# A change to a kernel

A Trainium2 kernel in raw Bass. Each change is traced through the code before it is run; then its result is given, and at the end why.

## The inputs

From the reference program:

~~~python
D_MODEL = 1024
BATCH = 1
SEQ = 512
DEPTH = 2
HEAD_DIM = 64
D_RNN = D_MODEL // 2
H_RNN = D_RNN // HEAD_DIM
RNN_BLOCK = D_RNN // H_RNN
CONV_W = 4
RG_C = 8.0
H_FOX = (D_MODEL // 2) // HEAD_DIM
FOX_W = H_FOX * HEAD_DIM
H_SB = D_MODEL // HEAD_DIM
SB_W = H_SB * HEAD_DIM
D_FF = 11 * D_MODEL // 4
Q_BLOCK = 128
RMS_EPS = 1e-6
N_EVEN = (DEPTH + 1) // 2
N_ODD = DEPTH // 2
HY_IN = 2 * D_RNN + 3 * FOX_W + H_FOX
HY_MIX = D_RNN + FOX_W
DEPTH_2 = 1
GRID_W = 64
CTX_LEN = 256
CHUNK = 128
RET_HEADS = 4
RET_DK = 128
RET_DV = 128
ML_HEADS = 4
ML_DH = 128
RET_W = RET_HEADS * RET_DK
RET_VW = RET_HEADS * RET_DV
ML_W = ML_HEADS * ML_DH
N_ML_GATES = 4 * ML_HEADS
FFN_HIDDEN = -((-8 * D_MODEL) // (3 * 256)) * 256
ROPE_BASE = 10000.0
EPS = 1e-6
IN_WIDTHS = (RET_W, RET_W, RET_VW, RET_VW, ML_W, ML_W, ML_W, ML_W, N_ML_GATES, D_MODEL, D_MODEL)
IN_COLS = sum(IN_WIDTHS)
_drawn_inputs = setup_inputs
def setup_inputs(seed=0):
    out = dict(first_inputs(seed))
    for name, value in second_inputs(seed + 1).items():
        if name != "x":
            out[name + "_2"] = value
    return out
def setup_inputs(seed=0):
    import zlib
    import numpy as np
    out = dict(_drawn_inputs(seed))
    spreads = {}
    factors = {'rg_gate_b': 8.0,
     'fox_qk_norm': 4.487,
     'b_ada_2': 2.796,
     'norm1_gain_2': 7.507,
     'norm2_gain_2': 8.0,
     'final_gain_2': 2.834}
    for name, (base, spread) in spreads.items():
        noise = np.random.default_rng([zlib.crc32(name.encode()), seed]).standard_normal(out[name].shape)
        drawn = base * np.exp(spread * noise) if base else spread * noise
        out[name] = __import__('jax').numpy.asarray(drawn.astype(out[name].dtype))
    for name, factor in factors.items():
        out[name] = (out[name] * factor).astype(out[name].dtype)
    return out
~~~

## The kernel

This version passes the check below. Parts that the changes do not touch are left out, as marked.

~~~python
from contextlib import ExitStack
import numpy as np
import concourse.bass as bass
from concourse import mybir
P = 128
D, S, SC = 1024, 512, 256
KT = D // P
FF = 2816
FT = FF // P
UNIT = 2048
UC = 256
FOXH, SBH, HD = 8, 16, 64
NH = 4
TB = S // P
# ... lines 15 to 19 left out
_n = 0
for _name, _k in (("ffn0", 8), ("ffn1", 8), ("ffn2", 8), ("ffn3", 8), ("mix0", 8), ("mix1", 8), ("norm1", 8),
                  ("norm2", 8), ("final", 8), ("b_ada", 48), ("conv_w", 16), ("conv_b", 4), ("gate_b", 8),
                  ("soft", 12), ("qk", 2), ("fox_b", 1), ("ml_b", 2), ("cond", 16)):
# ... lines 24 to 30 stand in the diff
U_FFN = [0, 49, 83, 133, 209]
U_HY, U_HYO, U_SB, U_SBO, U_B2, U_B2O = 34, 45, 117, 129, 167, 205
N_UNITS = 243
class Tally:
    def __init__(self, sem):
        self.sem, self.n = sem, 0
    def up(self, k=1):
        self.n += k
        return self.sem, k
    def now(self):
        return self.sem, self.n
# ... lines 42 to 58 left out
def build(nc, A):
    ctx = ExitStack()
    with ctx:
# ... lines 62 to 69 left out
        XT = sb("XT", [P, KT, S])
        HH, HL = sb("HH", [P, KT, S], F32R), sb("HL", [P, KT, S], F32R)
# ... lines 72 to 75 left out
        IDENT, ONES = sb("IDENT", [P, P]), sb("ONES", [P, P])
        EPSC = sb("EPSC", [P, 1])
        SQT, SSACC, RINV = sb("SQT", [P, 2, S]), sb("SSACC", [P, S]), sb("RINV", [P, S])
        HT = sb("HT", [P, 2, S])
        SPT = sb("SPT", [P, 8, 12])
        MOD = sb("MOD", [P, 48, 2])
        CSC = sb("CSC", [P, 3, KT])
        QKG = sb("QKG", [P, 2])
        RCOL = sb("RCOL", [P, TB])
        CS = sb("CS", [P, 16])
        LGS = sb("LGS", [P, 20])
        NGC, GCP, WS = sb("NGC", [P, 8]), sb("GCP", [P, 8]), sb("WS", [P, 8, 2])
        CEX, TE = sb("CEX", [P, 4]), sb("TE", [P, 4])
        SIL, G = HT, SQT
# ... lines 90 to 102 left out
        lead = [("RQ", [P, 4, S], F32), ("MQ", [P, 4, S], F32), ("RK", [P, 4, S], F32), ("RV", [P, TB, 512], F32),
                ("MK", [P, 4, S], F32), ("MV", [P, TB, 512], F32), ("CRK", [P, 2, 512], F32),
                ("CRV", [P, 2, 512], F32), ("CMK", [P, 2, 512], F32), ("CMV", [P, 2, 512], F32)]
        b2 = layout("b2", lead + [("CT", [P, KT, SC], F32), ("HCH", [P, KT, SC], F32R), ("HCL", [P, KT, SC], F32R),
                                  ("ROPE", [P, 2, S], F32), ("SW", [P, 2, S], F32)])
        gr = layout("gr", lead + [("IG", [P, S + SC], F32), ("FG", [P, S + SC], F32)])
        rw = layout("rw", lead + [("CT", [P, KT, SC], F32), ("REL", [P, 896], F32), ("MX", [P, 896], F32), ("POS", [P, S], F32),
                                  ("QF", [P, 2, S], F32), ("SM", [P, TB, S], F32), ("KS", [P, 4, P], F32), ("ST", [P, 2, P], F32)])
        mw = layout("mw", lead + [("MO", [P, 4, S], F32), ("F", [P, S + SC], F32), ("GM", [P, S + SC], F32),
                                  ("AB", [P, S + SC], F32), ("SEL", [P, 8, P], F32), ("GCOL", [P, 6, 36], F32), ("ONE", [P, S], F32),
                                  ("MSK", [P, 2, P], F32), ("KS", [P, 2, 2, P], F32), ("QW", [P, 2, S], F32)])
        ml = layout("ml", lead[:2] + [("W0", [P, TB, S], F32), ("C0", [P, 4, S], F32)] + lead[4:6] + [("W1", [P, TB, S], F32), ("RG", [P, 4, S], F32)])
        po = layout("po", [("MH", [P, KT, S], F32R), ("YH", [P, KT, S], F32R), ("YL", [P, KT, S], F32R), ("ML", [P, KT, S], F32R),
                           ("CT", [P, KT, SC], F32), ("BG", [P, 8, S], F32)])
        def col(name, i=0, n=1, rows=P):
            c = VCOLS[name][0] + i
            return VEC[0:rows, c:c + n]
        def gain_of(name, t):
            return VEC[:, :].rearrange("p (n o) -> p n o", o=1)[:, t + VCOLS[name][0], :]
        def f32(ap):
# ... lines 123 to 129 stand in the diff
            "qk_sq", "qk_ss", "qk_rms", "qk_norm", "f_abs", "f_ln", "c_ready", "c_hi", "c_lo", "fx_const", "sb_const", "sb_sl", "sb_half", "sb_half_out",
            "fx_s", "fx_max", "fx_exp", "fx_p", "fx_t", "fx_pt", "fx_o",
            "sb_z", "sb_ln", "sb_tri", "sb_exp", "sb_o",
            "csq", "css_acc", "css_sum", "crms", "cht", "chh", "ch_ready", "rope_sw", "rope_done",
# ... lines 134 to 138 left out
        T["cond_ready"] = Tally(sem("cond_ready"))
# ... lines 140 to 152 left out
        def LA(m):
            return SPT[:, 6, m:m + 1]
        def LAN(m):
            return SPT[:, 6, 4 + m:5 + m]
        def SQC(t):
            return SQT[:, t % 2, 0:SC]
# ... lines 159 to 173 left out
        def _(sp):
            def load(slot, unit):
                sp.dma_start(RAW[slot][:, :], A["weights"][unit]).then_inc(raw_loaded[slot], 16)
            sp.dma_start(XT[:, :, :], A["x"]).then_inc(*T["x_upd"].up(16))
            load(0, 0)
            load(1, 1)
            with sp.Fori(0, (N_UNITS - 2) // 2) as i:
                for s in range(2):
                    sp.wait_ge(T["w_lo"].sem, 2 * i + s + 1)
                    load(s, 2 * i + s + 2)
            sp.wait_ge(T["w_lo"].sem, N_UNITS - 2)
            load((N_UNITS - 1) % 2, N_UNITS - 1)
            sp.wait_ge(T["ht_ready"].sem, 8 * (N_NORM["final"] - N_LATE) + 8)
            sp.dma_start(A["out"], XT[:, :, :]).then_inc(*T["out_stored"].up(16))
            sp.wait_ge(*T["out_stored"].now())
        @block.gpsimd
        def _(pool):
            def const(dst, src):
                pool.dma_start(dst, src).then_inc(*T["const_in"].up(16))
            def conditioning(f):
                def half(u, h):
                    pool.dma_start(ADAW[:, :], A["w_ada"][u, :, 1024 * h:1024 * h + 1024]).then_inc(*T["ada_in"].up(16))
                half(ADA_PER * f, 0)
                with pool.Fori(0, ADA_PER - 1) as i:
                    pool.wait_ge(T["ada_step"].sem, 16 * i + (16 * ADA_PER * f + 8))
                    half(i + ADA_PER * f, 1)
                    pool.wait_ge(T["ada_step"].sem, 16 * i + (16 * ADA_PER * f + 16))
                    half(i + (ADA_PER * f + 1), 0)
                pool.wait_ge(T["ada_step"].sem, 16 * ADA_PER * (f + 1) - 8)
                half(ADA_PER * (f + 1) - 1, 1)
            conditioning(0)
            pool.wait_ge(T["ada_mod"].sem, ADA_PER)
            pool.wait_ge(T["visit_done"].sem, U_HY)
            pool.memset(hy["UP"][:, :, 0:4], 0.0).then_inc(*T["up_clear"].up())
            const(hy["BD"][:, :, :], A["c_gates"])
            const(hy["B64"][:, :], A["c_b64"])
            const(hy["PT"][:, 1, 2, 0:P], A["c_causal"])
# ... lines 211 to 216 stand in the diff
            pool.wait_ge(T["visit_done"].sem, U_B2)
            const(b2["CT"][:, :, :], A["ctx"])
            const(b2["ROPE"][:, :, :], A["c_rope"])
            pool.wait_ge(T["rope_done"].sem, 8)
            pool.wait_ge(T["visit_done"].sem, U_B2 + V_RET)
            const(rw["REL"][:, :], A["c_rel"])
            const(rw["POS"][:, :], A["c_pos"])
            pool.wait_ge(T["rt_out"].sem, 4)
            const(mw["SEL"][:, :, :], A["c_sel_ml"])
            const(mw["MSK"][:, :, :], A["c_msk_ml"])
        @block.scalar
        def _(act):
            st, sm = T["act_step"], T["small"]
# ... lines 230 to 233 left out
            def split(u):
                if u < N_UNITS:
                    act.wait_ge(raw_loaded[u % 2], 16 * (u // 2 + 1))
                    split_hi(u % 2, u - 1 if u >= 2 else None)
            def split_at(base, per, i, off):
# ... lines 239 to 241 left out
                split_hi(u % 2, free if not isinstance(free, int) or free > 0 else None)
            def logs_table():
                act.preload_act_table_set("natural_log_exp_and_others")
            def root_inverse(dst, src, width):
                act.activation(dst, src, ACT.Ln, scale=1.0 / width, bias=EPSC[:, 0:1]).then_inc(*st.up())
                act.wait_ge(*st.now())
                return act.activation(dst, dst, ACT.Exp, scale=-0.5)
            def inverse(m):
                logs_table()
                act.wait_ge(T["ss_sum"].sem, m + 1)
                root_inverse(RINV[:, :], PS[:, 4, :], D).then_inc(*T["rms_ready"].up())
            def high_x(name, t):
                act.activation(HH[:, t, :], XT[:, t, :], ACT.Copy, scale=gain_of(name, t)).then_inc(*T["hh_ready"].up())
            def norm(m, shift=None):
# ... lines 256 to 258 left out
                for kt in range(KT):
                    act.wait_ge(T["ht_ready"].sem, 8 * (m - N_LATE) + kt + 1)
                    if shift is None:
                        ins = act.activation(HH[:, kt, :], HT[:, kt % 2, :], ACT.Copy)
# ... lines 263 to 269 stand in the diff
                    norm(m_, shift)
                def high_g(i):
                    act.wait_ge(T["g_mul"].sem, 22 * n + 2 * i + 2)
                    for m in range(2):
                        last = act.activation(GH[:, 2 * i + m, :], G[:, m, :], ACT.Copy)
                    last.then_inc(*T["gh_ready"].up())
                def pair(i, first):
                    split_at(u0, 2, i, 1)
# ... lines 278 to 283 stand in the diff
                        act.wait_ge(T["visit_done"].sem, 2 * i + v0 + 1)
                    for m in range(2):
                        if late:
                            act.wait_ge(T["a_ready"].sem, 2 * i + (22 * n + m + 1))
                        act.activation(SIL[:, m, :], SIL[:, m, :] if late else PS[:, m, :], ACT.Silu).then_inc(*T["silu_ready"].up())
                pair(0, True)
                with act.Fori(1, FFN_IN // 2) as i:
                    pair(i, False)
                high_g(FFN_IN // 2 - 1)
                residual(RES[f"ffn{n}"], u0 + FFN_IN, 3, n < 4, ("mix0", "ffn2", "mix1", None, None)[n])
            def residual(r, u0, chunks, loop, then=None):
                def group(i, j):
                    for c in range(chunks):
                        if not (isinstance(i, int) and u0 + chunks * (2 * i + j) + c + 1 >= N_UNITS):
                            split_at(u0, 2 * chunks, i, chunks * j + c + 1)
                    act.wait_ge(T["ss_acc"].sem, 4 * i + (8 * (r + 1) + 2 * j))
                    act.wait_ge(T["x_upd"].sem, 4 * i + (X0 + 8 * r + 2 * j + 2))
                    for m in range(2 * (then is not None)):
                        high_x(then, 4 * i + (2 * j + m))
                    for m in range(2):
                        act.activation(SQT[:, m, :], XT[:, 4 * i + 2 * j + m, :], ACT.Square).then_inc(*T["sq_ready"].up())
                if loop:
                    with act.Fori(0, 2) as i:
# ... lines 307 to 312 left out
            def feat(dst, i, b, func=ACT.Copy, scale=1.0):
                for m in range(2):
                    last = act.activation(dst[:, 2 * i + m, :], PS[:, b + m, :], func, scale=scale)
                return last
            def tok(dst, i, b, blocks=TB, scale=1.0):
                for t in range(0, blocks, 2):
                    last = act.activation(dst[:, t:t + 2, UC * i:UC * i + UC],
# ... lines 320 to 342 stand in the diff
                for m in range(4):
                    act.wait_ge(T["rg_mm"].sem, 4 * g + m + 1)
                    act.activation(dst[:, m, :], PS[:, m, :], ACT.Sigmoid, bias=col("gate_b", 4 * g + m)).then_inc(*T["rg_sig"].up())
            def squares(t0):
                act.wait_ge(T["evac"].sem, 4 if t0 < 4 else 6)
                for t in (t0, t0 + 1):
# ... lines 349 to 351 left out
                    act.activation(SQT[:, t % 2, :], src, ACT.Square).then_inc(*T["qk_sq"].up())
            def roots(t0):
                logs_table()
                for t in (t0, t0 + 1):
# ... lines 356 to 360 left out
                    root_inverse(HT[:, t % 2, :], PS[:, t % 2, :], HD).then_inc(*T["qk_rms"].up())
# ... lines 362 to 372 left out
            act.wait_ge(*T["rg_sig"].now())
            act.wait_ge(T["xc_ready"].sem, 4)
            for m in range(4):
                act.activation(hy["UP"][:, m, 0:S], hy["R"][:, m, :], ACT.Exp, scale=LA(m)).then_inc(*st.up())
            act.wait_ge(*st.now())
            for m in range(4):
                act.activation(hy["R"][:, m, :], hy["R"][:, m, :], ACT.Tanh, scale=LAN(m)).then_inc(*T["rg_at"].up())
# ... lines 380 to 398 left out
            act.activation(fa, fa, ACT.Exp, scale=-1.0).then_inc(*st.up())
            act.wait_ge(*st.now())
            act.activation(fa, fa, ACT.Ln, bias=1.0).then_inc(*T["f_ln"].up())
            act.wait_ge(T["const_in"].sem, 16 * 4)
# ... lines 403 to 433 left out
            act.wait_ge(T["const_in"].sem, 16 * 7)
            for n, name in enumerate(("TRI", "NONE", "MASK")):
                act.activation(sbm[name][:, :], sbm["W"][:, 0, P * n:P * n + P], ACT.Copy)
            act.activation(sbm["EYE"][:, :], IDENT[:, :], ACT.Copy).then_inc(*T["sb_const"].up())
            def sb_logs(h):
# ... lines 439 to 443 left out
                act.wait_ge(*st.now())
                act.activation(E, E, ACT.Exp, scale=-1.0).then_inc(*st.up())
                act.wait_ge(*st.now())
                act.activation(E, E, ACT.Ln, bias=1.0).then_inc(*T["sb_ln"].up())
            def sb_weights(h):
                act.wait_ge(T["sb_tri"].sem, h + 1)
                if h == 0:
                    act.wait_ge(*T["sb_const"].now())
                if h >= 2:
                    act.wait_ge(T["sb_o"].sem, h - 1)
                act.activation(sbm["W"][:, h % 2, :], zs(h)[:, 0:1280], ACT.Exp).then_inc(*T["sb_exp"].up())
# ... lines 455 to 480 left out
            def take(k):
                (name, i), b = B2_VISITS[k][1], bank(k)
                act.wait_ge(T["visit_done"].sem, U_B2 + k + 1)
                if name in ("rq", "rk"):
                    scale = P ** -0.5 if name == "rk" else 1.0
# ... lines 486 to 504 left out
                else:
                    kind, scale = B2_VISITS[k][0], P ** -0.5 if name in ("crk", "mk", "cmk") else 1.0
# ... lines 507 to 512 left out
            for k in range(V_RET):
                if k == 2:
                    act.wait_ge(T["const_in"].sem, 16 * 9)
                    act.wait_ge(T["ss_acc"].sem, 8 * (N_NORM["norm1"] + 1))
                    for t in range(KT):
                        if t >= 2:
                            act.wait_ge(T["css_acc"].sem, t - 1)
                        act.activation(SQC(t), b2["CT"][:, t, :], ACT.Square).then_inc(*T["csq"].up())
# ... lines 521 to 532 left out
            for h in range(NH):
                act.wait_ge(T["rt_e"].sem, h + 1)
                act.activation(rw["MX"][:, :], rw["MX"][:, :], ACT.Exp).then_inc(*T["rt_x"].up())
                if h:
                    retained(h - 1)
                act.activation(rw["QF"][:, 0, :], rw["POS"][:, :], ACT.Exp, scale=LGS[:, h:h + 1]).then_inc(*T["rt_qx"].up())
                act.activation(rw["QF"][:, 1, :], rw["POS"][:, :], ACT.Exp, scale=LGS[:, 12 + h:13 + h],
                               bias=LGS[:, 16 + h:17 + h]).then_inc(*T["rt_qx"].up())
# ... lines 541 to 543 left out
                act.activation(TE[:, 2:4], CEX[:, 2:4], ACT.Exp, scale=LGS[:, 4 + h:5 + h]).then_inc(*T["rt_ce"].up())
# ... lines 545 to 550 left out
            act.activation(mw["AB"][0:36, :], mw["AB"][0:36, :], ACT.Exp, scale=-1.0).then_inc(*st.up())
            act.wait_ge(*st.now())
            act.activation(mw["AB"][0:36, :], mw["AB"][0:36, :], ACT.Ln, bias=1.0).then_inc(*T["ml_ln"].up())
# ... lines 554 to 558 left out
            act.activation(GCP[:, :], PS[:, 1, 0:8], ACT.Copy, scale=-1.0).then_inc(*T["ml_gc"].up())
            act.wait_ge(*T["ml_gc"].now())
            for k in range(2 * NH):
                r = 32 * (k % 2) + k // 2
                act.activation(WS[:, k, :], mw["GCOL"][:, 0:2, r], ACT.Exp, bias=NGC[:, k:k + 1]).then_inc(*T["ml_ws"].up())
# ... lines 564 to 570 left out
            for k in range(2 * NH):
# ... lines 572 to 584 left out
                act.activation(HT[:, d, :], PS[:, 3, :], ACT.Exp).then_inc(*T["ml_w"].up())
# ... lines 586 to 588 left out
            for t in range(0, 8, 2):
                srcs = [b2["RQ" if t < 4 else "MQ"][:, (t + m) % 4, :] for m in range(2)]
                for m in range(2):
# ... lines 592 to 594 left out
                    act.activation(SQT[:, m, :], srcs[m], ACT.Square).then_inc(*T["hn_sq"].up())
# ... lines 596 to 606 left out
            for i in range(2):
# ... lines 608 to 613 left out
                for m in range(4):
                    act.wait_ge(T["up_m"].sem, 4 * i + m + 1)
                    act.activation(po["MH"][:, 4 * i + m, :], SQT[:, m % 2, :], ACT.Copy).then_inc(*T["up_hi"].up())
# ... lines 617 to 619 left out
            ffn(4, lambda kt: MOD[:, 24 + kt, 0:1])
            norm(N_NORM["final"])
        @block.vector
        def _(dve):
            st, sm = T["dve_step"], T["small"]
# ... lines 625 to 627 left out
            def split(u):
                if u < N_UNITS:
                    split_lo(u % 2, u)
            def split_at(base, per, i, off):
                split_lo((base + off) % 2, per * i + (base + off))
            def step(ins):
                ins.then_inc(*st.up())
                dve.wait_ge(*st.now())
            def low_x(m, name, t):
                dve.wait_ge(T["hh_ready"].sem, t + (8 * m + 1))
                dve.scalar_tensor_tensor(HL[:, t, :], XT[:, t, :], gain_of(name, t), f32(HH[:, t, :]), ALU.mult, ALU.subtract)\
                    .then_inc(*T["h_ready"].up())
            def norm(m, gain, shift=None):
                dve.wait_ge(T["rms_ready"].sem, m + 1)
                final = m == N_NORM["final"]
                def scaled(kt):
                    dst = XT[:, kt, :] if final else HT[:, kt % 2, :]
                    if kt >= 2 and not final:
                        dve.wait_ge(T["h_ready"].sem, 8 * m + kt - 1)
                    dve.scalar_tensor_tensor(dst, XT[:, kt, :], gain(kt), RINV[:, :], ALU.mult, ALU.mult).then_inc(*T["ht_ready"].up())
                def low(kt):
                    dve.wait_ge(T["hh_ready"].sem, 8 * m + kt + 1)
                    if shift is None:
                        ins = dve.tensor_tensor(HL[:, kt, :], HT[:, kt % 2, :], f32(HH[:, kt, :]), ALU.subtract)
                    else:
                        ins = dve.scalar_tensor_tensor(HL[:, kt, :], HT[:, kt % 2, :], shift(kt), f32(HH[:, kt, :]), ALU.add, ALU.subtract)
                    ins.then_inc(*T["h_ready"].up())
                scaled(0)
                for kt in range(KT):
                    if kt + 1 < KT:
# ... lines 658 to 660 left out
            def sum_square(count, slot):
                dve.wait_ge(T["sq_ready"].sem, count + 1)
                dve.wait_ge(T["ss_acc"].sem, count)
                dve.tensor_tensor(SSACC[:, :], SSACC[:, :], SQT[:, slot, :], ALU.add).then_inc(*T["ss_acc"].up())
            def rms_columns():
                dve.wait_ge(T["rcol_mm"].sem, T["rcol_ready"].n + 1)
                dve.tensor_copy(RCOL[:, :], PS[:, 2 if T["rcol_ready"].n == 0 else 7, 0:TB]).then_inc(*T["rcol_ready"].up())
                dve.wait_ge(*T["rcol_ready"].now())
            def over_rms(dst, i, b, t0, blocks):
                for t in range(blocks):
# ... lines 671 to 684 stand in the diff
                            dve.wait_ge(T["ada_step"].sem, 16 * u + (2 * k + j - 1))
                            ins = dve.scalar_tensor_tensor(ACC[:, j, :], w, c, ACC[:, j, :], ALU.mult, ALU.add)
                        ins.then_inc(T["ada_step"].sem, 1)
            def modulation(i, base):
                dve.wait_ge(T["ada_mm"].sem, i + (base + 1))
# ... lines 690 to 696 stand in the diff
                    norm(m_, gain, shift)
                def scaled(i, first):
                    if first:
                        dve.wait_ge(T["rms_ready"].sem, m_ + 1)
                    if not first or n:
# ... lines 702 to 705 left out
                def gated(i):
                    if not isinstance(i, int) or 22 * n + 2 * i > 0:
# ... lines 708 to 716 left out
                    for m in range(2 * late):
                        dve.wait_ge(T["g_scaled"].sem, 2 * i + (22 * n + m + 1))
                        dve.tensor_tensor(G[:, m, :], G[:, m, :], SIL[:, m, :], ALU.mult).then_inc(*T["g_mul"].up())
# ... lines 720 to 746 stand in the diff
                cleared = st.n
                def group(i, j):
                    for c in range(chunks):
                        if not (isinstance(i, int) and u0 + chunks * (2 * i + j) + c + 1 >= N_UNITS):
                            split_at(u0, 2 * chunks, i, chunks * j + c + 1)
                    dve.wait_ge(T["visit_done"].sem, 2 * chunks * i + (u0 + chunks * (j + 1)))
                    for m in range(2):
                        t = 4 * i + 2 * j + m
                        dve.scalar_tensor_tensor(XT[:, t, :], PS[:, 4 + 2 * j + m, :], scale if isinstance(scale, float) else scale(t),
                                                 XT[:, t, :], ALU.mult, ALU.add).then_inc(*T["x_upd"].up())
# ... lines 757 to 759 left out
                    for m in range(2):
                        sum_square(4 * i + (8 * (r + 1) + 2 * j + m), m)
                if loop:
                    with dve.Fori(0, 2) as i:
                        group(i, 0)
                        group(i, 1)
                else:
                    for i in range(2):
                        group(i, 0)
# ... lines 769 to 803 stand in the diff
                split(U_HY + k + 1)
            def convolve(m):
                taps = [UP[:, m, 1 + j:1 + j + S] for j in range(4)]
                step(dve.tensor_scalar(XC[:, m, :], taps[0], col("conv_w", m), col("conv_b", m), ALU.mult, ALU.add))
                for j in range(1, 4):
                    ins = dve.scalar_tensor_tensor(XC[:, m, :], taps[j], col("conv_w", 4 * j + m), XC[:, m, :], ALU.mult, ALU.add)
# ... lines 810 to 812 left out
            def gain(m):
                dve.wait_ge(T["rg_at"].sem, m + 1)
                if m:
                    dve.wait_ge(*T["rg_b2"].now())
                step(dve.tensor_tensor(HT[:, 0, :], UP[:, m, 0:S], UP[:, m, 0:S], ALU.mult))
                dve.scalar_tensor_tensor(R[:, m, :], HT[:, 0, :], 1.0, R[:, m, :], ALU.add, ALU.mult).then_inc(*T["rg_b2"].up())
            def recur(m):
                dve.wait_ge(T["rg_sq"].sem, m + 1)
                step(dve.tensor_tensor(I[:, m, :], I[:, m, :], R[:, m, :], ALU.mult))
                step(dve.tensor_tensor_scan(XC[:, m, :], UP[:, m, 0:S], I[:, m, :], 0.0, ALU.mult, ALU.add))
                dve.tensor_tensor(XC[:, m, :], XC[:, m, :], hy["GT"][:, m, :], ALU.mult).then_inc(*T["y_f32"].up())
            def normed(t):
                dst = (hy["Q"] if t < 4 else hy["K"])[:, t % 4, :]
                dve.wait_ge(T["qk_rms"].sem, t + 1)
                dve.scalar_tensor_tensor(dst, dst, QKG[:, t // 4:t // 4 + 1], HT[:, t % 2, :], ALU.mult, ALU.mult).then_inc(*T["qk_norm"].up())
            def take(k):
# ... lines 829 to 832 left out
                elif name == "f":
                    last = dve.tensor_tensor(F0, PS[0:8, b, :], RINV[0:8, :], ALU.mult)
                else:
                    dst, o = (UP, 4) if name == "u" else (hy["GT" if name == "gate" else name.upper()], 0)
                    for m in range(2):
                        last = dve.tensor_tensor(dst[:, 2 * i + m, o:S + o], PS[:, b + m, :], RINV[:, :], ALU.mult)
# ... lines 839 to 887 left out
            step(dve.tensor_scalar(F0, F0, col("fox_b", rows=8), None, ALU.add))
# ... lines 889 to 897 left out
            dve.tensor_tensor_scan(C[0:8, :], F2, F0, 0.0, ALU.mult, ALU.add).then_inc(*T["c_ready"].up())
# ... lines 899 to 910 left out
            def fox_norm(h):
                dve.wait_ge(T["fx_exp"].sem, TB * (h + 1))
                sums = hy["ST"][:, h % 2, TB:2 * TB]
                step(dve.reciprocal(sums, sums))
# ... lines 915 to 920 left out
            for h in range(FOXH):
                fox_max(h)
                fox_norm(h)
                if h % 2:
# ... lines 925 to 930 stand in the diff
                ins = dve.scalar_tensor_tensor(CSC[:, k, :], MOD[:, lo:lo + 8, j], 1.0, col(g, 0, 8), ALU.add, ALU.mult)
                if k < 2:
# ... lines 933 to 939 stand in the diff
                    dve.wait_ge(T["visit_done"].sem, U_SB + k + 1)
                else:
                    dve.wait_ge(T["sb_half"].sem, k - 2)
                if name == "v":
                    last = over_rms(sbm["V"], i, 7 if b is None else b, 2 * s, 2)
                else:
                    last = dve.scalar_tensor_tensor(sbm[name.upper()][:, 2 * i + s, :], PS[:, 7 if b is None else b, :],
                                                    HD ** -0.5 if name == "q" else 1.0, RINV[:, :], ALU.mult, ALU.mult)
                if s:
                    last.then_inc(*T["evac"].up())
                elif b is None:
                    last.then_inc(*T["sb_half_out"].up())
            for k in range(3):
                split(U_SB + k + 1)
# ... lines 954 to 959 left out
            def sb_soft(h):
# ... lines 961 to 964 left out
                step(dve.scalar_tensor_tensor(E, zs(h)[:, 0:1280], 0.0, E, ALU.max, ALU.add))
# ... lines 966 to 970 left out
            for h in range(SBH):
                sb_soft(h)
                for k, s in sb_halves(h):
                    take_half(k, s)
                    if s == 0:
                        split(U_SB + k + 1)
# ... lines 977 to 980 left out
            ffn(3)
            norm(N_NORM["norm1"], lambda kt: CSC[:, 0, kt:kt + 1], lambda kt: MOD[:, kt, 0:1])
            def prepare(k):
                split(U_B2 + k + 1)
            prepare(0)
            for k in range(V_RET):
                if k == 2:
                    step(dve.memset(SSC, 0.0))
                    for t_ in range(KT):
                        dve.wait_ge(T["csq"].sem, t_ + 1)
                        dve.tensor_tensor(SSC, SSC, SQC(t_), ALU.add).then_inc(*T["css_acc"].up())
                        dve.wait_ge(*T["css_acc"].now())
                if k == 4:
                    dve.wait_ge(T["crms"].sem, 1)
                    for t_ in range(KT):
                        if t_ >= 2:
                            dve.wait_ge(T["ch_ready"].sem, t_ - 1)
                        dve.scalar_tensor_tensor(SQC(t_), b2["CT"][:, t_, :], CSC[:, 1, t_:t_ + 1], RINC, ALU.mult, ALU.mult).then_inc(*T["cht"].up())
                        dve.wait_ge(T["chh"].sem, t_ + 1)
# ... lines 1000 to 1002 left out
                if name in ("rq", "rk"):
                    dve.wait_ge(T["const_in"].sem, 16 * 9)
                    for m in range(2):
# ... lines 1006 to 1013 left out
                        dve.tensor_tensor(q, q, b2["SW"][:, 0, :], ALU.add).then_inc(*T["rope_done"].up())
                prepare(k + 1)
            dve.wait_ge(T["const_in"].sem, 16 * 11)
            dve.wait_ge(T["evac"].sem, ev(V_RET - 1))
            MX, SM, KS = rw["MX"], rw["SM"], rw["KS"]
            for h in range(NH):
# ... lines 1020 to 1022 left out
                dve.scalar_tensor_tensor(MX[:, :], rw["REL"][:, :], LGS[:, h:h + 1], MX[:, :], ALU.mult, ALU.min).then_inc(*T["rt_e"].up())
# ... lines 1024 to 1056 left out
            dve.tensor_tensor(F[0:36, :], F[0:36, :], GM[0:36, :], ALU.add).then_inc(*T["ml_rows"].up())
# ... lines 1058 to 1074 left out
            dve.wait_ge(T["const_in"].sem, 16 * 13)
            own_keys(0)
            own_keys(1)
            for h in range(NH):
                for d_ in range(2):
# ... lines 1080 to 1082 left out
                    dve.tensor_tensor(mw["QW"][:, d_, :], b2["MQ"][:, h, :], SQT[:, d_, :], ALU.mult).then_inc(*T["ml_qw"].up())
# ... lines 1084 to 1090 left out
                for d_ in range(2):
# ... lines 1092 to 1099 left out
                    else:
                        step(dve.tensor_tensor(den, PS[:, 4, :], den, ALU.mult))
                        dve.wait_ge(T["ml_h"].sem, k)
                        dve.tensor_tensor(b2["MQ"][:, h, :], SSACC[:, :], den, ALU.add).then_inc(*T["ml_h"].up())
# ... lines 1104 to 1106 left out
            for m in range(4):
                dve.wait_ge(*T["ml_h"].now())
                dve.tensor_tensor(b2["MQ"][:, m, :], b2["MQ"][:, m, :], mw["MO"][:, m, :], ALU.mult).then_inc(*T["hn_in"].up())
            for t_ in range(8):
                y = b2["RQ" if t_ < 4 else "MQ"][:, t_ % 4, :]
                dve.wait_ge(T["hn_rms"].sem, t_ + 1)
# ... lines 1113 to 1125 left out
            for i in range(2):
# ... lines 1127 to 1133 left out
                for m in range(4):
# ... lines 1135 to 1139 left out
                    dve.tensor_tensor(b, a, b, ALU.add).then_inc(*T["up_m"].up())
                    dve.wait_ge(*T["up_m"].now())
# ... lines 1142 to 1146 left out
            ffn(4, lambda kt: CSC[:, 2, kt:kt + 1], lambda kt: MOD[:, 24 + kt, 0:1], lambda t: MOD[:, 40 + t, 0:1])
            norm(N_NORM["final"], lambda kt: col("final", kt))
        @block.tensor
        def _(pe):
# ... lines 1151 to 1154 left out
            def tile(x, k, tokens):
                return x[k][:, 0:tokens] if isinstance(x, list) else x[:, k, 0:tokens]
            def feature_major(slot, xh, xl, banks, tokens=S, k0=0, n=KT, start=True, stop=True, width=UC, ready=None, m0=0):
# ... lines 1158 to 1166 left out
            def token_major(slot, xh, xl, b, blocks, t0=0):
                wh, wl = (w[slot][:, :].rearrange("p (k c) -> p k c", c=UC) for w in (WH, WL))
                for t in range(blocks):
                    out = PS[:, b + t // 2, UC * (t % 2):UC * (t % 2) + UC]
                    c = slice(P * (t0 + t), P * (t0 + t) + P)
                    for k in range(KT):
                        last = three(out, xh[:, k, c], xl[:, k, c], wh[:, k, :], wl[:, k, :], k == 0, k == KT - 1)
                return last
            def norm(m):
                pe.wait_ge(T["ss_acc"].sem, 8 * (m + 1))
                pe.matmul(PS[:, 4, :], ONES[:, :], SSACC[:, :], start=True, stop=True).then_inc(*T["ss_sum"].up())
            def rms_columns(b):
                for t in range(TB):
                    last = pe.matmul(PS[:, b, t:t + 1], RINV[:, P * t:P * t + P], IDENT[:, 0:1], start=True, stop=True)
                last.then_inc(*T["rcol_mm"].up())
            def ffn(n):
                m = N_NORM[FFN_NORM[n]]
                u0, late = U_FFN[n], m < N_LATE
                if not late:
                    norm(m)
                carries = n < N_ADA // ADA_PER
                def conditioning(i):
                    u = i + ADA_PER * n
                    pe.wait_ge(T["ada_step"].sem, 16 * i + (16 * ADA_PER * n + 16))
                    if not isinstance(i, int) or u > 0:
                        pe.wait_ge(T["ada_mod"].sem, u)
                    for m in range(2):
# ... lines 1194 to 1200 stand in the diff
                            pe.wait_ge(T["g_mul" if s else "a_ready" if late else "silu_ready"].sem, 2 * i + 22 * n)
                        feature_major((u0 + s) % 2, HH, HL, banks, ready=8 * m if first and s == 0 else None)\
# ... lines 1203 to 1215 stand in the diff
                    for c, n in enumerate(chunks):
                        u = u0 + len(chunks) * j + c
                        pe.wait_ge(T["w_lo"].sem, 2 * len(chunks) * i + (u + 1))
                        if g0 is not None:
                            pe.wait_ge(T["g_ready"].sem, g0 + sum(chunks[:c + 1]))
                        if c == 0:
                            pe.wait_ge(T["x_upd"].sem, 4 * i + (X0 + 8 * r + 2 * j - 2))
                        feature_major(u % 2, xh, xl, (4 + 2 * j, 5 + 2 * j), k0=sum(chunks[:c]), n=n, start=c == 0,
                                      stop=c == len(chunks) - 1).then_inc(*T["visit_done"].up())
                if loop:
                    with pe.Fori(0, 2) as i:
# ... lines 1227 to 1232 left out
            def project(u, kind, b, ready=None):
# ... lines 1234 to 1236 left out
                elif kind == "cgates":
                    last = feature_major(u % 2, b2["HCH"], b2["HCL"], (b, b + 1), tokens=SC)
                elif kind == "tok":
                    last = token_major(u % 2, HH, HL, b, TB)
# ... lines 1241 to 1247 stand in the diff
                    pe.wait_ge(T["evac"].sem, EV["hy"] + k - 1)
                project(U_HY + k, HY_VISITS[k][0], hy_bank(k), 8 * N_NORM["mix0"] if k == 0 else None)
            def gates(g):
                for m in range(4):
# ... lines 1252 to 1255 left out
            def head_sums(t0):
                for t in (t0, t0 + 1):
# ... lines 1258 to 1260 left out
                    pe.matmul(PS[:, t % 2, :], hy["B64"][:, :], SQT[:, t % 2, :], start=True, stop=True).then_inc(*T["qk_ss"].up())
# ... lines 1262 to 1267 left out
            pe.wait_ge(T["const_in"].sem, 16 * 4)
# ... lines 1269 to 1295 left out
            def values(out_bank, h, v, probs, widths):
                r = slice(64 * (h % 2), 64 * (h % 2) + 64)
                for j in range(TB):
                    last = pe.matmul(PS[r, out_bank, P * j:S], v[:, j, HD * h:HD * h + HD], probs(j), start=j == 0, stop=True,
# ... lines 1300 to 1399 left out
            for k in range(V_RET):
                if k == 4:
                    pe.wait_ge(T["css_acc"].sem, 8)
                    pe.wait_ge(T["evac"].sem, ev(2))
                    pe.matmul(PS[:, 4, 0:SC], ONES[:, :], SSC, start=True, stop=True).then_inc(*T["css_sum"].up())
# ... lines 1405 to 1443 left out
            pe.wait_ge(T["const_in"].sem, 16 * 13)
# ... lines 1445 to 1500 left out
            for p in range(4):
                visit(V_UP + p)
                for t in (2 * p, 2 * p + 1):
# ... lines 1504 to 1506 left out
                    pe.matmul(PS[:, t % 2, :], ONES[:, :], SQT[:, t % 2, :], start=True, stop=True).then_inc(*T["hn_ss"].up())
# ... lines 1508 to 1572 left out
def _pack(a):
# ... lines 1574 to 1576 left out
    ffn = [_ffn_units(g["ffn_w_in"][l, k], g["ffn_w_out"][l, k]) for l in range(2) for k in range(2)]
# ... lines 1578 to 1627 left out
def kernel(**inputs):
# ... lines 1629 to 1631 left out
    arrays, A = {}, {}
    for name, a in _pack(inputs).items():
        arrays["in_" + name] = a
        A[name] = nc.dram_tensor("in_" + name, a.shape, F32, kind="ExternalInput").ap()
    A["out"] = nc.dram_tensor("out_t", (P, KT, S), F32, kind="ExternalOutput").ap()
# ... lines 1637 to 1639 left out
~~~

## The check

Each version is built for the chip and then run in the instruction-level simulator with its race detector on. The run must end, and the outputs must be finite and agree with the reference within bounds. A version can fail by a data race, a semaphore race, a deadlock, NaN or inf, wrong values, a read of memory that it has not written, or a refusal by the build. The simulator fills memory that was never written with NaN and refuses most reads of bytes that still belong to an earlier tile. The race detector takes semaphore waits and drains, with what follows from them, as order. Queue order serves between TensorE's matmuls and transposes, except in the row-tile case below; on another engine it does not order a compute instruction's write after an earlier compute instruction's read, whatever the distance. It also counts as data races, when nothing orders them, two engines on one PSUM bank and 32-partition quadrant, reads included; two matmuls from different row tiles of one tiling mode into one bank and quadrant; and two Pool instructions in which different Q7 cores both read or both write the same 16 partitions, the cores being counted from each operand's start partition. A wait on an engine's compute instruction covers its earlier compute instructions. Most reads of SBUF or PSUM bytes last written under another tensor's name are refused, padding included.

## Change 1, to the kernel above

~~~diff
--- before.py
+++ after.py
@@ -24,7 +24,7 @@
     VCOLS[_name] = (_n, _k)
     _n += _k
 NVEC = _n
-N_ADA, ADA_PER = 24, 12
+N_ADA, ADA_PER = 24, 8
 FFN_IN, FFN_OUT = 22, 12
 FFN_UNITS = FFN_IN + FFN_OUT
 FFN_CHUNKS = (8, 8, 6)
@@ -123,7 +123,7 @@
             return ap.bitcast(F32)
         raw_loaded = [sem(f"raw_loaded{s}") for s in range(2)]
         T = {n: Tally(sem(n)) for n in (
-            "vec_in", "x_upd", "const_in", "ada_in", "ada_step", "ada_mm", "ada_mod", "mod_ready", "small", "act_step", "dve_step", "pool_step",
+            "vec_in", "small_in", "x_upd", "const_in", "ada_in", "ada_step", "ada_mm", "ada_mod", "mod_ready", "small", "act_step", "dve_step", "pool_step",
             "w_hi", "w_lo", "visit_done", "evac", "sq_ready", "ss_acc", "ss_sum", "rms_ready", "ht_ready", "hh_ready",
             "h_ready", "rcol_mm", "rcol_ready", "a_ready", "silu_ready", "g_scaled", "g_mul", "gelu_ready", "gh_ready", "g_ready", "out_stored",
             "xc_ready", "rg_mm", "rg_sig", "rg_at", "rg_b2", "rg_sq", "y_f32", "y_hi", "y_ready", "up_clear",
@@ -211,6 +211,8 @@
             const(hy["PT"][:, 1, 0:2, :], A["c_sel_fox"])
             pool.wait_ge(T["visit_done"].sem, U_FFN[1])
             conditioning(1)
+            conditioning(2)
+            pool.wait_ge(T["ada_mod"].sem, N_ADA)
             pool.wait_ge(T["visit_done"].sem, U_SB)
             for n, (name, src) in enumerate((("TRI", "c_tri"), ("NONE", "c_negones"), ("MASK", "c_strict"))):
                 const(sbm["W"][:, 0, P * n:P * n + P], A[src])
@@ -263,7 +265,7 @@
                     else:
                         ins = act.activation(HH[:, kt, :], HT[:, kt % 2, :], ACT.Identity, bias=shift(kt))
                     ins.then_inc(*T["hh_ready"].up())
-            def ffn(n, shift=None):
+            def ffn(n, shift=None, lead=None):
                 u0, v0, m_ = U_FFN[n], U_FFN[n], N_NORM[FFN_NORM[n]]
                 late = m_ < N_LATE
                 if not late:
@@ -278,6 +280,8 @@
                     if not first:
                         high_g(i - 1)
                     elif late:
+                        if lead:
+                            lead()
                         inverse(m_)
                     split_at(u0, 2, i, 2)
                     if not late:
@@ -320,23 +324,27 @@
                                           PS[:, b + t // 2, :].rearrange("p (t c) -> p t c", t=2), ACT.Copy, scale=scale)
                 return last
             act.dma_start(VEC[:, :], A["vec"]).then_inc(*T["vec_in"].up(16))
-            act.dma_start(IDENT[:, :], A["c_ident"]).then_inc(*T["vec_in"].up(16))
-            act.dma_start(ONES[:, :], A["c_ones"]).then_inc(*T["vec_in"].up(16))
-            act.dma_start(CEX[:, :], A["c_cex"]).then_inc(*T["vec_in"].up(16))
-            act.wait_ge(*T["vec_in"].now())
+            for dst, name in ((IDENT, "c_ident"), (ONES, "c_ones"), (CEX, "c_cex")):
+                act.dma_start(dst[:, :], A[name]).then_inc(*T["small_in"].up(16))
+            act.wait_ge(T["vec_in"].sem, 16)
             act.activation(CS[:, :], col("cond", 0, 16), ACT.Silu).then_inc(*T["cond_ready"].up())
-            act.wait_ge(sm.sem, 1)
-            act.activation(SPT[:, 1, :], SPT[:, 0, :], ACT.Exp, scale=-1.0).then_inc(*sm.up())
-            act.wait_ge(sm.sem, 3)
-            act.activation(SPT[:, 3, :], SPT[:, 2, :], ACT.Ln).then_inc(*sm.up())
             act.wait_ge(T["x_upd"].sem, X0)
             for t in range(KT):
-                if t >= 2:
-                    act.wait_ge(T["ss_acc"].sem, t - 1)
                 high_x("ffn0", t)
-                act.activation(SQT[:, t % 2, :], XT[:, t, :], ACT.Square).then_inc(*T["sq_ready"].up())
-            split(0)
-            ffn(0)
+                if t == 1:
+                    split(0)
+            def start_sums():
+                for t in range(KT):
+                    if t >= 2:
+                        act.wait_ge(T["ss_acc"].sem, t - 1)
+                    act.activation(SQT[:, t % 2, :], XT[:, t, :], ACT.Square).then_inc(*T["sq_ready"].up())
+                act.wait_ge(*T["small_in"].now())
+                logs_table()
+                act.wait_ge(sm.sem, 1)
+                act.activation(SPT[:, 1, :], SPT[:, 0, :], ACT.Exp, scale=-1.0).then_inc(*sm.up())
+                act.wait_ge(sm.sem, 3)
+                act.activation(SPT[:, 3, :], SPT[:, 2, :], ACT.Ln).then_inc(*sm.up())
+            ffn(0, lead=start_sums)
             def prepare(k):
                 split(U_HY + k + 1)
             def gate(g, dst):
@@ -671,14 +679,13 @@
                     last = dve.tensor_scalar(dst[:, t0 + t, UC * i:UC * i + UC], PS[:, b + t // 2, UC * (t % 2):UC * (t % 2) + UC],
                                              RCOL[:, t0 + t:t0 + t + 1], None, ALU.mult)
                 return last
-            def conditioning(u, first=False):
-                for k in range(KT):
-                    if k % 4 == 0:
-                        dve.wait_ge(T["ada_in"].sem, 32 * u + 4 * k + 16)
+            def conditioning(u, h):
+                dve.wait_ge(T["ada_in"].sem, 32 * u + 16 * h + 16)
+                for k in range(4 * h, 4 * h + 4):
                     for j in range(2):
                         w, c = ADAW[:, UC * (k % 4):UC * (k % 4) + UC], CS[:, 2 * k + j:2 * k + j + 1]
                         if k == 0:
-                            if not first:
+                            if not isinstance(u, int) or u > 0:
                                 dve.wait_ge(T["ada_mm"].sem, u)
                             ins = dve.tensor_scalar(ACC[:, j, :], w, c, None, ALU.mult)
                         else:
@@ -690,7 +697,7 @@
                 for m in range(2):
                     ins = dve.tensor_copy(MOD[:, 2 * i + (2 * base + m), :], PS[:, 7, 2 * m:2 * m + 2])
                 ins.then_inc(T["ada_mod"].sem, 1)
-            def ffn(n, gain=None, shift=None, scale=0.5):
+            def ffn(n, gain=None, shift=None, scale=0.5, lead=None):
                 u0, m_ = U_FFN[n], N_NORM[FFN_NORM[n]]
                 late = m_ < N_LATE
                 if not late:
@@ -720,27 +727,30 @@
                     dve.wait_ge(T["gh_ready"].sem, i + 11 * n + 1)
                     for m in range(2):
                         dve.tensor_tensor(GL[:, 2 * i + m, :], G[:, m, :], f32(GH[:, 2 * i + m, :]), ALU.subtract).then_inc(*T["g_ready"].up())
-                def pair(i, first):
+                def pair(i, first, carry):
                     split_at(u0, 2, i, 1)
                     if not first:
                         gated(i - 1)
+                    elif lead:
+                        lead()
+                    if carry:
+                        if not first:
+                            modulation(i - 1, ADA_PER * n)
+                        conditioning(i + ADA_PER * n, 0)
                     split_at(u0, 2, i, 2)
                     if late:
                         scaled(i, first)
-                    if n < N_ADA // ADA_PER:
-                        if first:
-                            conditioning(ADA_PER * n, n == 0)
-                            modulation(0, ADA_PER * n)
-                            conditioning(ADA_PER * n + 1)
-                        else:
-                            modulation(i, ADA_PER * n)
-                            conditioning(i + (ADA_PER * n + 1))
-                pair(0, True)
-                with dve.Fori(1, FFN_IN // 2) as i:
-                    pair(i, False)
+                    if carry:
+                        conditioning(i + ADA_PER * n, 1)
+                carries = n < N_ADA // ADA_PER
+                pair(0, True, carries)
+                with dve.Fori(1, ADA_PER) as i:
+                    pair(i, False, carries)
+                if carries:
+                    modulation(ADA_PER - 1, ADA_PER * n)
+                with dve.Fori(ADA_PER, FFN_IN // 2) as i:
+                    pair(i, False, False)
                 gated(FFN_IN // 2 - 1)
-                if n < N_ADA // ADA_PER:
-                    modulation(ADA_PER - 1, ADA_PER * n)
                 residual(RES[f"ffn{n}"], u0 + FFN_IN, 3, n < 4, scale, ("mix0", "ffn2", "mix1", None, None)[n])
             def residual(r, u0, chunks, loop, scale, then=None):
                 dve.memset(SSACC[:, :], 0.0).then_inc(*st.up())
@@ -769,35 +779,39 @@
                         group(i, 1)
             step(dve.memset(EPSC[:, :], EPS))
             step(dve.memset(SSACC[:, :], 0.0))
-            dve.wait_ge(T["vec_in"].sem, 64)
-            dve.wait_ge(T["cond_ready"].sem, 1)
+            dve.wait_ge(T["vec_in"].sem, 16)
             Z = col("soft", 0, 12)
             a, e, u, l, d, t, la, sp = (SPT[:, k, :] for k in range(8))
             dve.scalar_tensor_tensor(a, Z, -1.0, Z, ALU.mult, ALU.max).then_inc(*sm.up())
-            dve.wait_ge(sm.sem, 2)
-            sm.n = 2
-            dve.tensor_scalar(u, e, 1.0, None, ALU.add).then_inc(*sm.up())
-            dve.wait_ge(sm.sem, 4)
-            step(dve.tensor_scalar(d, u, -1.0, 1e-7, ALU.add, ALU.max))
-            step(dve.reciprocal(d, d))
-            step(dve.tensor_tensor(l, l, e, ALU.mult))
-            step(dve.tensor_tensor(l, l, d, ALU.mult))
-            step(dve.scalar_tensor_tensor(t, u, 1.0, e, ALU.is_equal, ALU.mult))
-            step(dve.tensor_tensor(l, l, t, ALU.add))
-            step(dve.tensor_scalar(t, Z, -1.0, 0.0, ALU.mult, ALU.max))
-            step(dve.tensor_tensor(sp, t, l, ALU.add))
-            step(dve.tensor_scalar(SPT[:, 6, 0:4], SPT[:, 7, 0:4], -8.0, None, ALU.mult))
-            step(dve.tensor_scalar(SPT[:, 6, 4:8], SPT[:, 7, 0:4], 8.0, None, ALU.mult))
-            step(dve.tensor_scalar(LGS[:, 0:8], SPT[:, 7, 4:12], -1.0, None, ALU.mult))
-            step(dve.tensor_copy(LGS[:, 8:16], SPT[:, 7, 4:12]))
-            step(dve.tensor_scalar(LGS[:, 16:20], SPT[:, 7, 8:12], -(S + 1.0), None, ALU.mult))
-            step(dve.tensor_scalar(QKG[:, 0:1], col("qk", 0), HD ** -0.5, None, ALU.mult))
-            step(dve.tensor_copy(QKG[:, 1:2], col("qk", 1)))
             for t_ in range(KT):
                 low_x(N_NORM["ffn0"], "ffn0", t_)
-                sum_square(t_, t_ % 2)
-            split(0)
-            ffn(0)
+                if t_ == 1:
+                    split(0)
+            def start_sums():
+                for t_ in range(KT):
+                    sum_square(t_, t_ % 2)
+                dve.wait_ge(T["small_in"].sem, 48)
+                dve.wait_ge(T["cond_ready"].sem, 1)
+                dve.wait_ge(sm.sem, 2)
+                sm.n = 2
+                dve.tensor_scalar(u, e, 1.0, None, ALU.add).then_inc(*sm.up())
+                dve.wait_ge(sm.sem, 4)
+                step(dve.tensor_scalar(d, u, -1.0, 1e-7, ALU.add, ALU.max))
+                step(dve.reciprocal(d, d))
+                step(dve.tensor_tensor(l, l, e, ALU.mult))
+                step(dve.tensor_tensor(l, l, d, ALU.mult))
+                step(dve.scalar_tensor_tensor(t, u, 1.0, e, ALU.is_equal, ALU.mult))
+                step(dve.tensor_tensor(l, l, t, ALU.add))
+                step(dve.tensor_scalar(t, Z, -1.0, 0.0, ALU.mult, ALU.max))
+                step(dve.tensor_tensor(sp, t, l, ALU.add))
+                step(dve.tensor_scalar(SPT[:, 6, 0:4], SPT[:, 7, 0:4], -8.0, None, ALU.mult))
+                step(dve.tensor_scalar(SPT[:, 6, 4:8], SPT[:, 7, 0:4], 8.0, None, ALU.mult))
+                step(dve.tensor_scalar(LGS[:, 0:8], SPT[:, 7, 4:12], -1.0, None, ALU.mult))
+                step(dve.tensor_copy(LGS[:, 8:16], SPT[:, 7, 4:12]))
+                step(dve.tensor_scalar(LGS[:, 16:20], SPT[:, 7, 8:12], -(S + 1.0), None, ALU.mult))
+                step(dve.tensor_scalar(QKG[:, 0:1], col("qk", 0), HD ** -0.5, None, ALU.mult))
+                step(dve.tensor_copy(QKG[:, 1:2], col("qk", 1)))
+            ffn(0, lead=start_sums)
             XC, R, I, UP = hy["XC"], hy["R"], hy["I"], hy["UP"]
             F1, F2, F0, C = hy["PT"][0:8, 0, 0, :], hy["PT"][0:8, 0, 1, :], hy["PT"][0:8, 0, 2, :], hy["PT"][:, 0, 3, :]
             def prepare(k):
@@ -925,6 +939,8 @@
                     out_low(5 + h // 2, HY_YH[4 + h // 2], HY_YL[4 + h // 2], PS[:, 6 + h // 2 % 2, :])
             residual(RES["hy"], U_HYO, 1, True, 1.0, "ffn1")
             ffn(1)
+            ffn(2)
+            dve.wait_ge(T["ada_mod"].sem, N_ADA)
             for j in range(2):
                 step(dve.tensor_tensor(MOD[:, :, j], MOD[:, :, j], col("b_ada", 0, 48), ALU.add))
             for k, (g, lo, j) in enumerate((("norm1", 8, 0), ("norm1", 8, 1), ("norm2", 32, 0))):
@@ -933,7 +949,6 @@
                     step(ins)
             ins.then_inc(*T["mod_ready"].up())
             dve.wait_ge(*T["mod_ready"].now())
-            ffn(2)
             def take_half(k, s, b=None):
                 name, i = SB_VISITS[k][1]
                 if s or b is not None:
@@ -1194,7 +1209,7 @@
                         for j in range(2):
                             last = pe.matmul(PS[:, 7, 2 * m + j:2 * m + j + 1], ACC[:, j, P * m:P * m + P], ONES[:, 0:1], start=True, stop=True)
                     last.then_inc(T["ada_mm"].sem, 1)
-                def pair(i, first):
+                def pair(i, first, carry):
                     for s, banks in ((0, (0, 1)), (1, (2, 3))):
                         pe.wait_ge(T["w_lo"].sem, 2 * i + (u0 + s + 1))
                         if not first:
@@ -1203,13 +1218,13 @@
                             .then_inc(*T["visit_done"].up())
                         if late and first and s == 0:
                             norm(m)
-                        if carries and (s == 1 if first else s == 0):
-                            conditioning(i)
-                pair(0, True)
-                with pe.Fori(1, FFN_IN // 2) as i:
-                    pair(i, False)
-                if carries:
-                    conditioning(ADA_PER - 1)
+                    if carry:
+                        conditioning(i)
+                pair(0, True, carries)
+                with pe.Fori(1, ADA_PER) as i:
+                    pair(i, False, carries)
+                with pe.Fori(ADA_PER, FFN_IN // 2) as i:
+                    pair(i, False, False)
                 residual(RES[f"ffn{n}"], u0 + FFN_IN, FFN_CHUNKS, GH, GL, n < 4, 22 * n)
             def residual(r, u0, chunks, xh, xl, loop, g0=None):
                 def group(i, j):
@@ -1241,7 +1256,7 @@
                 else:
                     last = token_major(u % 2, b2["HCH"], b2["HCL"], b, 2)
                 last.then_inc(*T["visit_done"].up())
-            pe.wait_ge(*T["vec_in"].now())
+            pe.wait_ge(*T["small_in"].now())
             ffn(0)
             def visit(k):
                 if k >= 4:
~~~

### Trace

**Step 1: the hunks.**
- `ADA_PER` goes 12→8 and `N_ADA` stays 24, so three ffns carry conditioning.
- Semaphore `small_in` is new.
- Pool: `conditioning(2)` directly after `conditioning(1)`, then a wait on `ada_mod` 24.
- ACT: `ffn` gains `lead`. IDENT, ONES and CEX move to `small_in`; squares and the softplus part move into `start_sums`.
- DVE: `conditioning(u, h)` works on half units (ADAW, ACC, `ada_in`, `ada_step`, `ada_mm`). `pair` gets `carry`, with loops 1..7 and 8..10. `modulation` reads bank 7 and writes MOD.
- DVE start: sums and softplus move into `start_sums`.
- DVE later: `ffn(2)` moves before the `b_ada` addition, which now waits for `ada_mod` 24.
- PE: `conditioning(i)` ends each carrying pair, and PE first waits for `small_in`.

**Step 2: start-up inputs.** Is VEC ready for its readers? ACT waits for `vec_in` 16 before `col("cond")`, and DVE waits for 16 before `col("soft")`. One DMA now feeds that semaphore, so 16 means it landed. Three DMAs feed `small_in`. Its waits are ACT's `.now()`, DVE's 48 and PE's `.now()`, traced after the three `up(16)` calls, so 48: the full total. PE's ONES and IDENT are covered.

**Step 3: can the two leads block each other?**
- ACT issues high_x 0 and 1, `split(0)`, high_x 2..7, unit 1's split, then Square 0 and 1. Square 2 waits for `ss_acc` 1.
- DVE issues `a`, low_x 0..7 with its split after 1, unit 1's split, then `sum_square(0)`, which waits for `sq_ready` 1. Square 7 waits for `ss_acc` 6, given by sum 5. No cycle.
- For `small`, DVE's `a` gives 1, ACT Exp 2, DVE add 3, ACT Ln 4. The waits are 1, 2, 3, 4 in turn.
- EPSC is stepped before `a`, so ACT's wait for `small` ≥ 1 covers it before `inverse`.
- PE `norm` waits for `ss_acc` 8 after its first visit, which needs `w_lo` 1 and h_ready, both given before either lead. Closed.

**Step 4: conditioning inside `ffn(0)`.**
- Pair 0: DVE `conditioning(0,0)` waits for `ada_in` 16 and raises `ada_step` to 8. Pool sees 8 and loads half 1. DVE waits for `ada_in` 32 and raises `ada_step` to 16. Pool, at 16, loads `(1,0)`.
- PE `conditioning(0)` waits for `ada_step` 16, then `ada_mm` becomes 1.
- DVE pair 1: `modulation(0)` waits for `ada_mm` 1. `conditioning(1,0)` waits for `ada_mm` 1 again before overwriting ACC.
- PE conditioning 1 waits for `ada_mod` 1 before rewriting bank 7, which DVE has given.
- Middle trip, i=4: `modulation(3)`, then halves of unit 4; `ada_in` waits 144 and 160; `ada_step` reaches 80, PE's threshold.
- Last, i=7: `ada_step` 128, then `modulation(7)` makes `ada_mod` 8.
- Inner waits `16u + 2k + j - 1` name the same j's step at k-1: for k=4, j=0 the value is 7, reached after step (3,0). Right.

**Step 5: does a wait cycle appear in the pair order?** PE's pair i second visit waits for `g_mul` 2i (n=0). DVE gives it in `gated(i-1)`, ahead of `modulation(i-1)` and of that pair's halves. PE finished `conditioning(i-1)` in pair i-1, so DVE's wait on `ada_mm` holds too. No cycle.

**Step 6: bank 7 against the residual.** Residual j=1 writes banks 6 and 7 after j=0's last chunk waited for `g_ready` 22. Those values come from `gated(10)`, issued on DVE after `modulation(7)`; a wait covers earlier instructions of that engine. The bank 7 read is ordered.

**Step 7: Pool between conditioning blocks.** For f=0 the block ends with `half(7, 1)`, followed by `pool.wait_ge(T["ada_mod"].sem, ADA_PER)`. That wait shows the last half was consumed before `conditioning(1)`. For f=1:
- It starts with `half(8,0)`. The loop i=0..6 waits 136, 144, …; the last trip i=6 waits 232 for `half(14,1)` and 240 for `half(15,0)`.
- Then `pool.wait_ge(T["ada_step"].sem, 16 * ADA_PER * (f + 1) - 8)`, that is 248, and `half(15, 1)` is issued.
- The next line is `conditioning(2)`, whose first statement `half(ADA_PER * f, 0)` is `half(16, 0)` with no wait before it.

Is anything ordering `half(16,0)` after `half(15,1)`? Both write `ADAW[:, :]`, the full tensor, from different columns. The first wait in `conditioning(2)` is `16 * i + 264`, after the DMA. The new wait for `N_ADA` comes after the whole block. The Trainium skill's DMA page says that two DMAs, even on one queue, are not ordered in their writes; only the completion semaphore is. Nothing on Pool waits for `ada_in` either.

**Step 8: follow that to the reader.** DVE's `conditioning(15,1)` waits for `ada_in` 32·15+32 = 512 and reads ADAW in k=4..7, making `ada_step` 249..256. `half(16,0)` needed 256 first and has only 248. Its write therefore races with `half(15,1)`'s write and with DVE's reads. If it lands early, unit 15 is multiplied by unit 16's weights. The two DMAs are also in flight together on `ada_in`, so the wait for 512 can be met by a mix of their increments, a second kind of fault at the same spot.

**Step 9: remaining places.** `conditioning(2)` runs in units 83..116, before U_SB = 117, with `ada_mod` reaching 24. The `b_ada` addition waits for 24 and rewrites MOD after `ffn(2)`, whose `modulation` writes it last. The single increment of `mod_ready` remains, with DVE's wait for it. Nothing there fails earlier.

**Step 10: weighing.** The missing wait between blocks 1 and 2 is in program order on every schedule, since the second DMA is issued immediately after the first onto the same bytes. Forecast: a data race on ADAW, met in `ffn(1)`'s last carrying pair. The mixed-increment race on `ada_in` follows from it and ranks second; wrong values would be third.

Verdict before the run: it fails with a data race (chance of passing: 4 in 100).

### Result

The version failed with a data race.

~~~text
RaceCondition: Single-core race (core 0)
WRITE(ff_ADAW) without proper synchronization with prior op WRITE(ff_ADAW) that updates ada_in to 512, but this WRITE only waited on ada_in >= 496. Both are SDMA packets (numbered per (queue, engine) ring, over the whole run, in the order their producers registered them): prior is packets on SWDGE queue 0 (qPoolDynamic) engines 0,1,2,3,4,5,6,7,8,9,10,11,12,13,14,15 (#35 on engine 0); current is packets on SWDGE queue 0 (qPoolDynamic) engines 0,1,2,3,4,5,6,7,8,9,10,11,12,13,14,15 (#36 on engine 0): same ring (engine 0), but no packet from #35 up to (not including) #36 carries DMB or WB, and a b [cut]
Prior Instruction I-162 :  PL DMACopy wait:S[ada_step]>=248 out=[dt.float32@ff_ADAW_set:[[1024, 128], [1, 1024]]] in=[dt.float32@in_w_ada_set+3933184:[[2048, 128], [1, 1024]]] queue=qPoolDynamic mode=Copy oob_is_err=True cce_op=AluOpType.bypass single_packet=False ant_dge_precooked=False  update:S[ada_in]+=16
Current Instruction I-163 :  PL DMACopy out=[dt.float32@ff_ADAW_set:[[1024, 128], [1, 1024]]] in=[dt.float32@in_w_ada_set+4194304:[[2048, 128], [1, 1024]]] queue=qPoolDynamic mode=Copy oob_is_err=True cce_op=AluOpType.bypass single_packet=False ant_dge_precooked=False  update:S[ada_in]+=16
~~~

## Trying a fix

Steps 7 and 8 found it. Prior I-162, gated by `ada_step` 248, is `half(15, 1)` and raises `ada_in` to 512; current I-163 is `half(16, 0)`, covered only to 496. The added `conditioning(2)` needs the separation that `ADA_PER` already gives the first two blocks.

~~~diff
--- before.py
+++ after.py
@@ -212,4 +212,5 @@
             pool.wait_ge(T["visit_done"].sem, U_FFN[1])
             conditioning(1)
+            pool.wait_ge(T["ada_mod"].sem, 2 * ADA_PER)
             conditioning(2)
             pool.wait_ge(T["ada_mod"].sem, N_ADA)
~~~

DVE raises `ada_mod` to 16 after it has waited for `ada_in` 512 and made the last reads of ADAW in `ffn(1)`. The new wait therefore orders the next DMA after both the write and the reads, and keeps its increment out of the earlier count. `ffn(1)` needs nothing later from Pool, so no wait cycle appears. The remaining risk is a hidden fault in the moved `ffn(2)` or its left-out neighbours. Chance of passing: 88 in 100.

The patched version passed the check.

The run confirms that waiting for `ada_mod` 16 closes the seam, with all three conditioning blocks kept; the patched version was not run on a chip. The patch cures the fault. It asks slightly more than ADAW needs: `ada_mod` 16 also follows PE's matmuls and DVE's copy for unit 15, so `half(16, 0)` loses its overlap with those. A wait for `ada_step` 256 at the same place would stop at the last reads.

## Why change 1 failed

The rule is the Trainium skill's DMA page: only the full completion count orders the writes of two DMAs, not the ring they share. Before the change, the only two calls of `conditioning` were separated by `pool.wait_ge(T["ada_mod"].sem, ADA_PER)`; that wait still guards the first seam but not the new one. By that page a chip is exposed too: unit 16's weights can overwrite unit 15's before or while DVE reads them (not run).

The trace in hindsight. The forecast of the failure was right, by the true cause. Step 7 decided it, and its waits hold when recounted, as do step 8's counts. The result confirms the write against write; the overlap with DVE's reads and the mixed increments on `ada_in` (step 8) were not reported. The patched version has neither, since DVE raises `ada_mod` to 16 only after its wait for the full `ada_in` count and its last reads of unit 15. Step 9 did not trace ACT's reads of MOD; the patched version's run shows no fault there in the simulator.

To carry over. When a block that fills one shared buffer by DMA is called again back to back, check that its first transfer is ordered after the last reader of the previous call, and not just after the wait before that call's final transfer.
